# Two-layer encoder: latent and windowed attention, gated recurrence, product-key expert feed-forward

A Trainium2 kernel in raw Bass, and a series of changes to it. Each change is traced through the code, then its result is given.

The kernel runs `DEPTH` = 2 layers over 256 tokens, held as two 128-row blocks. In each layer the Tensor engine transposes the normalised input, projects it into `bank[0]` to `bank[3]`, and puts six recurrent groups into banks 4 to 7 through `lru_bank(j)`. The Vector engine copies three of those groups into the padded buffer `lxp`, convolves `lxp` into `xc`, and also does the rotary work, the row maxima and the recurrent scans. The Scalar engine does exponentials, roots, Gelu and many copies out of PSUM, and the Pool engine helps with splits and products. SBUF regions are shared by hand-placed buffers, and counting semaphores that grow over both layers, together with drains on an engine's own queue, order every reuse.

## The inputs

The reference program's inputs, by name, type and shape:

~~~text
x: float32 [1, 256, 1024]
positions: int32 [1, 256]
norm_mix: float32 [2, 1024]
w_in: float32 [2, 1024, 1696]
q_norm: float32 [2, 256]
w_uq: float32 [2, 256, 576]
kv_norm: float32 [2, 128]
w_ukv: float32 [2, 128, 768]
conv_w: float32 [2, 4, 384]
conv_b: float32 [2, 384]
lru_wa: float32 [2, 2, 6, 64, 64]
lru_ba: float32 [2, 2, 6, 64]
lru_wx: float32 [2, 2, 6, 64, 64]
lru_bx: float32 [2, 2, 6, 64]
lru_lambda: float32 [2, 2, 384]
swa_sink: float32 [2, 4]
grp_norm: float32 [2, 1024]
w_out: float32 [2, 1024, 1024]
norm_ffn: float32 [2, 1024]
peer_wq: float32 [2, 1024, 2048]
peer_subkeys: float32 [2, 2, 128, 128]
peer_u: float32 [2, 16384, 1024]
peer_v: float32 [2, 16384, 1024]
norm_final: float32 [1024]
~~~

## The kernel

This version passes the check below. Parts that the changes do not touch are left out, as marked.

~~~python
from contextlib import ExitStack
import numpy as np
import concourse.bass as bass
from concourse import mybir
EPS = 1e-6
NEG_BIG = -1e30
P = 128
D = 1024
DC = D // P
SEQ = 256
NT = SEQ // P
DEPTH = 2
H_MLA, NOPE, ROPE, V_MLA = 6, 64, 32, 64
QK = NOPE + ROPE
Q_RANK, KV_RANK = 256, 128
MLA_W = H_MLA * V_MLA
LRU_W = 384
LC = LRU_W // P
LRU_C = 8.0
HALO = 3
H_SWA, KV_SWA, HD = 4, 2, 64
SWA_W = H_SWA * HD
WINDOW = 128
IN_A = Q_RANK + KV_RANK + ROPE + SWA_W + 2 * KV_SWA * HD
IN_W = IN_A + 2 * LRU_W
# ... lines 26 to 28 left out
PH = 8
NK = 128
TOP = 16
SLOTS = PH * TOP
PA, PB = 3, 4
PAIRS = PA * TOP + (TOP - PA) * PB
GT = 8
HK = NK // 2
RAWS = 4
# ... lines 38 to 41 left out
ALU = mybir.AluOpType
ACT = mybir.ActivationFunctionType
AX = mybir.AxisListType
MAX_NEG = -3.0e38
ROUND = 1.5 * 2.0 ** 23
TWO_PI_1, TWO_PI_2 = 6.28125, 0.00193500518798828125
TWO_PI_3 = 2 * np.pi - TWO_PI_1 - TWO_PI_2
PI_IN = 3.1415925
C_ID, C_IOTA, C_INV, C_MASK = 0, 128, 256, 304
C_EPS = C_MASK + NT * SEQ
C_W = C_EPS + 1
NF = HD // 2 + ROPE // 2
V_NMIX, V_NFFN, V_QN, V_KVN, V_GRP = 0, 8, 16, 18, 19
V_CW, V_CB, V_BA, V_BX, V_LAM, V_SINK = 27, 39, 42, 48, 54, 60
V_W = 64
def encoder(nc, x_in, pos_in, const_in, vec_in, w_in, w_uq, w_ukv, w_lru, w_out, w_q, sub_k,
            peer_u, peer_v, norm_f, x_spill, gates_dram, out):
    ctx = ExitStack()
    with ctx:
        def sem(name):
            return ctx.enter_context(nc.semaphore(name))
        base_byte = -(-nc.sbuf_base // 32) * 32
        ctx.enter_context(nc.sbuf_tensor("arena", [P, 53200], F32))
        def at(name, word, shape, dt=F32):
            return nc.alloc_sbuf_tensor_at(name, shape, dt, offset=base_byte + 4 * word)
# ... lines 67 to 75 left out
        ARENA_A = 7744
        ARENA_B = ARENA_A + 32768
# ... lines 78 to 93 left out
        OUT_ORDER = (0, 1, 2, 6, 7, 3, 4, 5)
        wq_hi = [at(f"wq_hi{r}", ARENA_A + 16384 + D * w, [P, DC, P], F32R)
                 for r, w in enumerate(OUT_ORDER + (8, 9, 10))]
        WQ_RING = len(wq_hi)
# ... lines 98 to 108 left out
        act_g = at("act_g", ARENA_A + HK * SEQ, [P, HK * SEQ])
        lxp = at("lxp", ARENA_A, [P, LC, SEQ + HALO])
        xc = at("xc", ARENA_A + 784, [P, LC, SEQ])
        lr = at("lr", ARENA_A + 1552, [P, 2, LC, SEQ])
        li = at("li", ARENA_A + 3088, [P, 2, LC, SEQ])
        la = at("la", ARENA_A + 4624, [P, 2, LC, SEQ])
        lt = at("lt", ARENA_A + 6160, [P, 2, LC, SEQ])
        proj = at("proj", ARENA_B, [P, NT, IN_A])
        cT = at("cT", ARENA_B + 9280, [P, 3, SEQ])
        qkT = at("qkT", ARENA_B + 2624, [P, H_MLA, 2 * SEQ])
        vb = at("vb", ARENA_B + 5696, [P, NT, H_MLA, V_MLA])
        sT = at("sT", ARENA_B + 6464, [P, 6, SEQ])
        o = at("o", ARENA_B + 8000, [P, NT, MLA_W + SWA_W])
        pr = at("pr", ARENA_B + 9280, [P, 2, NT * SEQ])
        prT = at("prT", ARENA_B + 10304, [P, 2, 2 * SEQ])
        lg = at("lg", ARENA_B + 11328, [P, LC, SEQ])
        sw = at("sw", ARENA_B + 12096, [P, NT * SEQ])
        raw = at("raw", ARENA_B, [P, RAWS, D])
        x_back = at("x_back", ARENA_B, [P, NT, D])
        hl = [at(f"hl{s}", ARENA_B + 4096 + 2048 * s, [P, 2, D], F32R) for s in range(2)]
        ROUTE = ARENA_B + 8192
# ... lines 130 to 148 left out
        bank = [ctx.enter_context(nc.psum_tensor(f"bank{b}", [P, 512], F32)) for b in range(8)]
        ident = const[:, C_ID:C_ID + P]
        iota = const[:, C_IOTA:C_IOTA + NK]
        eps = const[:, C_EPS:C_EPS + 1]
# ... lines 153 to 168 left out
        ang_ready, trig = sem("ang_ready"), sem("trig")
        x_ready, rms_ready, xs_ready, xT_ps, xT_ready = (
            sem(n) for n in ("x_ready", "rms_ready", "xs_ready", "xT_ps", "xT_ready"))
        proj_ps, proj_a, proj_d, lru_ps, lx_ready, lg_ready = (
            sem(n) for n in ("proj_ps", "proj_a", "proj_d", "lru_ps", "lx_ready", "lg_ready"))
        c_rms, cn_ready, cT_ps, cT_ready, q_ps, kv_ps, q_nope, q_rope, kv_a, k_rope, s_rope = (
            sem(n) for n in ("c_rms", "cn_ready", "cT_ps", "cT_ready", "q_ps", "kv_ps", "q_nope", "q_rope",
                             "kv_a", "k_rope", "s_rope"))
        qk_ps, qk_ready, sT_ps, sT_ready = (sem(n) for n in ("qk_ps", "qk_ready", "sT_ps", "sT_ready"))
        lam_u, lam_ready, xc_ready, gates_ps, gates_ready, a_ready, b_root, b_ready = (
            sem(n) for n in ("lam_u", "lam_ready", "xc_ready", "gates_ps", "gates_ready", "a_ready",
# ... lines 180 to 194 left out
        def q0(lay, half):
            return (2 * lay + half) * 2 * HK
        def halves(lay, half):
            return 2 * lay + half
        NG = SEQ // GT
        GB = GT // 2
        U_LOW = (HK - NG) // 4
        TURNS = HK // 4
        EARLY = 12
        def lru_bank(j):
            c = j % LC
            return bank[4 + 2 * (j // LC) + c // 2][:, (c % 2) * SEQ:(c % 2 + 1) * SEQ]
        def mix_bank(j):
            b, w = (4 + j // 2, j % 2) if j < 3 else (6, j - 3)
            return bank[b][:, w * SEQ:(w + 1) * SEQ]
# ... lines 210 to 213 left out
        def _(sp):
# ... lines 215 to 218 left out
            for lay in range(DEPTH):
# ... lines 220 to 232 left out
                sp.dma_start(skT[:], sub_k[lay]).then_inc(s_sk, 16)
                sp.wait_ge(lru_ps, 6 * (lay + 1))
                sp.wait_ge(proj_ps, 4 * (lay + 1))
                sp.dma_start(wq[:, PH:], w_q[lay, :, PH:]).then_inc(s_wq1, 16)
# ... lines 237 to 242 left out
                for half in range(2):
                    for table, run in ((peer_u, 0), (peer_v, HK)):
                        first = 1 if half == 0 and run == 0 else 0
                        def turn(m):
                            for s in range(RAWS):
                                sp.wait_ge(lo_done, m * 4 + (q0(lay, half) + run + s - 3))
                                sp.dma_start(raw[:, s], table[lay, bass.ds(m * 4 + (half * HK + s), 1)]
                                             .rearrange("a p e -> p (a e)")).then_inc(ld_raw[s], 16)
                        def gates_in(m, g):
                            sp.dma_start(gates[:, bass.ds(m * (2 * GT * HK) + g * GT * HK, 2 * GT * HK)]
                                         .rearrange("p (g e) -> p g e", g=2),
                                         gates_dram[bass.ds(m * 2 + g, 2)].rearrange("g p e -> p g e")
                                         ).then_inc(gates_back, 16)
                        MID = TURNS // 2
# ... lines 257 to 292 left out
                sp.dma_start(out[:, n], xs[:, n]).then_inc(s_out[n], 16)
            for n in range(NT):
                sp.wait_ge(s_out[n], 16)
        @block.tensor
        def _(pe):
            mm = nc.tensor.matmul
            tr = nc.tensor.transpose
            def transpose_x(o_):
                for n in range(NT):
                    pe.wait_ge(xs_ready, 2 * o_ + n + 1)
                    for c in range(DC):
                        b, w = bank[4 + c // 2], (c % 2) * SEQ
                        last = tr(b[:, w + n * P:w + (n + 1) * P], xs[:, n, c * P:(c + 1) * P], ident)
                        if c % 2 and n:
                            last.then_inc(xT_ps, 1)
            pe.wait_ge(s_const, 16)
            for lay in range(DEPTH):
                transpose_x(2 * lay)
                pe.wait_ge(xhi_ready, DC * (2 * lay + 1))
                HALF = IN_A // 2
                for c in range(DC):
                    for p_, (wait, x_, w_) in enumerate(((wa_hi, x_hi, win_a_hi[c % 4]), (wa_lo, x_hi, win_a_lo[:, c]),
                                                         (None, xT_lo, win_a_hi[c % 4]))):
                        if wait is not None:
                            pe.wait_ge(wait, DC * lay + c + 1)
                        elif c % 2 == 0:
                            pe.wait_ge(xT_lo_ready, DC // 2 * lay + c // 2 + 1)
                        for n in range(NT):
                            for half in range(2):
                                last = mm(bank[2 * n + half][:, 0:HALF], x_[:, c, n * P:(n + 1) * P],
                                          w_[:, half * HALF:(half + 1) * HALF], start=c == 0 and p_ == 0,
                                          stop=c == DC - 1 and p_ == 2)
                                if p_ == 2 and c == DC - 1:
                                    last.then_inc(proj_ps, 1)
                    if c < DC - 1:
                        last.then_inc(wa_used, 1)
                pe.wait_ge(xT_ready, DC * (2 * lay + 1))
                pe.wait_ge(wb_hi, DC * (lay + 1))
                pe.wait_ge(wb_lo, DC * (lay + 1))
                for j in range(2 * LC):
                    for p_, (w_, x_) in enumerate(((win_b_hi, x_hi), (win_b_lo, x_hi), (win_b_hi, xT_lo))):
                        for c in range(DC):
                            last = mm(lru_bank(j), w_[:, c, j * P:(j + 1) * P], x_[:, c, :],
                                      start=c == 0 and p_ == 0, stop=c == DC - 1 and p_ == 2)
                    last.then_inc(lru_ps, 1)
                    if j == 3:
                        pe.wait_ge(cn_ready, lay + 1)
                        for k in range(3):
                            for n in range(NT):
                                last = tr(bank[k // 2][:, (k % 2) * SEQ + n * P:(k % 2) * SEQ + (n + 1) * P],
                                          proj[:, n, k * P:(k + 1) * P], ident)
                        last.then_inc(cT_ps, 1)
                pe.wait_ge(cT_ready, 3 * (lay + 1))
                pe.wait_ge(s_wuq, 16 * (lay + 1))
                W3 = 3 * QK
                for n in range(NT):
                    for half in range(2):
                        for c in range(2):
                            last = mm(bank[2 * n + half][:, 0:W3], cT[:, c, n * P:(n + 1) * P],
                                      wuq[:, c, half * W3:(half + 1) * W3], start=c == 0, stop=c == 1)
                        last.then_inc(q_ps, 1)
                pe.wait_ge(lx_ready, 3 * (lay + 1))
                pe.wait_ge(lg_ready, 3 * (lay + 1))
                pe.wait_ge(s_wukv, 16 * (lay + 1))
                W3 = 3 * (NOPE + V_MLA)
                for n in range(NT):
                    for half in range(2):
                        mm(bank[4 + 2 * n + half][:, 0:W3], cT[:, 2, n * P:(n + 1) * P],
                           wukv[:, half * W3:(half + 1) * W3], start=True, stop=True).then_inc(kv_ps, 1)
                pe.wait_ge(xc_ready, lay + 1)
                pe.wait_ge(s_lru, 32 * (lay + 1))
                for g in range(12):
# ... lines 365 to 368 left out
                    mm(bank[4 + (g // 2) % 4][:, (g % 2) * SEQ:(g % 2 + 1) * SEQ], wlru[:, g, :],
                       xc[:, g % LC, :], start=True, stop=True).then_inc(gates_ps, 1)
                pe.wait_ge(q_nope, 4 * (lay + 1))
                pe.wait_ge(q_rope, 4 * (lay + 1))
                pe.wait_ge(kv_a, 4 * (lay + 1))
                pe.wait_ge(k_rope, 2 * (lay + 1))
                for h in range(H_MLA):
                    if h >= 4:
                        pe.wait_ge(qk_ready, H_MLA * lay + h - 3)
                    for w, src in enumerate((qb, kb)):
                        for n in range(NT):
                            last = tr(bank[h % 4][0:QK, w * SEQ + n * P:w * SEQ + (n + 1) * P],
                                      src[:, n, h, :], ident)
                    last.then_inc(qk_ps, 1)
                def windowed_T(k):
# ... lines 384 to 388 left out
                    for j in (2 * k, 2 * k + 1):
                        for n in range(NT):
                            last = tr(bank[4 + k % 2][0:HD, (j % 2) * SEQ + n * P:(j % 2) * SEQ + (n + 1) * P],
                                      proj[:, n, SQ0 + j * HD:SQ0 + (j + 1) * HD], ident)
                    last.then_inc(sT_ps, 1)
                NH = H_MLA + H_SWA
                def scores(h):
                    if h == H_MLA:
                        pe.wait_ge(sT_ready, 3 * (lay + 1))
                    if h >= 2:
                        pe.wait_ge(p_ready, NH * lay + h - 1)
                    for n in range(NT):
                        if h < H_MLA:
                            q_, k_ = qkT[0:QK, h, n * P:(n + 1) * P], qkT[0:QK, h, SEQ:]
                        else:
                            g = h - H_MLA
                            q_, k_ = sT[0:HD, g, n * P:(n + 1) * P], sT[0:HD, H_SWA + g // 2, :]
                        last = mm(bank[h % 2][:, n * SEQ:(n + 1) * SEQ], q_, k_, start=True, stop=True)
                    last.then_inc(sc_ps, 1)
                def transpose_p(h):
                    pe.wait_ge(p_ready, NH * lay + h + 1)
                    if h >= 2:
                        pe.wait_ge(pt_ready, NH * lay + h - 1)
                    for kt in range(NT):
                        for n in range(NT):
                            last = tr(bank[2 + h % 2][:, (kt * NT + n) * P:(kt * NT + n + 1) * P],
                                      pr[:, h % 2, n * SEQ + kt * P:n * SEQ + (kt + 1) * P], ident)
                    last.then_inc(pt_ps, 1)
                def weigh_v(h):
                    pe.wait_ge(pt_ready, NH * lay + h + 1)
                    if h >= 2:
                        pe.wait_ge(o_done, NH * lay + h - 1)
                    for n in range(NT):
                        for kt in range(NT):
                            if h < H_MLA:
                                v_ = vb[:, kt, h, :]
                            else:
                                g = (h - H_MLA) // 2
                                v_ = proj[:, kt, SV0 + g * HD:SV0 + (g + 1) * HD]
                            last = mm(bank[6 + h % 2][:, n * HD:(n + 1) * HD],
                                      prT[:, h % 2, (kt * NT + n) * P:(kt * NT + n + 1) * P], v_,
                                      start=kt == 0, stop=kt == NT - 1)
                    last.then_inc(o_ps, 1)
                pe.wait_ge(qk_ready, H_MLA * lay + 5)
                scores(0)
                pe.wait_ge(qk_ready, H_MLA * (lay + 1))
                for h in range(NH):
                    if h + 1 < NH:
                        scores(h + 1)
                    if h == 0:
                        windowed_T(0)
                        windowed_T(1)
                    transpose_p(h)
                    if h:
                        weigh_v(h - 1)
                    if h == 1:
                        windowed_T(2)
                def mixed_T(blocks):
                    for j in blocks:
                        for n in range(NT):
                            last = tr(mix_bank(j)[:, n * P:(n + 1) * P],
                                      o[:, n, j * P:(j + 1) * P], ident)
                    last.then_inc(oT_ps, 1)
                pe.wait_ge(on_ready, 2 * lay + 1)
                mixed_T((0, 1, 2))
                weigh_v(NH - 1)
                def out_pass(n, half, k, p_):
                    c = OUT_ORDER[k]
                    x_ = mix_lo if p_ == 2 else mix_hi
                    w_ = wout_lo[:, c] if p_ == 1 else wout_hi[k]
                    return mm(bank[2 * n + half][:], x_[:, c, n * P:(n + 1) * P],
                              w_[:, half * 512:(half + 1) * 512], start=k == 0 and p_ == 0, stop=k == DC - 1 and p_ == 2)
# ... lines 461 to 471 left out
                for k in range(5):
# ... lines 473 to 478 left out
                    if k == 2:
                        pe.wait_ge(mix_a, 3 * (lay + 1))
                        pe.wait_ge(ones_ready, lay + 1)
                        pe.wait_ge(osq_ready, lay + 1)
                        for c in range(LC):
                            last = mm(osum, ones[:], lt[:, 0, c, :], start=c == 0, stop=c == LC - 1)
                        last.then_inc(osum_ps, 1)
                    if k == 1:
# ... lines 487 to 529 left out
                query(1, (2,))
                pe.wait_ge(xT_ready, DC * (2 * lay + 2))
                key_scores(0)
                for i in range(2, 2 * PH):
# ... lines 534 to 577 left out
                for half in range(2):
                    Q, G, H = q0(lay, half), halves(lay, half) * HK, lay * NG
# ... lines 580 to 584 left out
                    if half == 0:
                        pe.wait_ge(eg_ready, lay + 1)
                        for w in range(3):
                            for n in range(NT):
                                last = tr(bank[6 + w // 2][:, (w % 2) * SEQ + n * P:(w % 2) * SEQ + (n + 1) * P],
                                          eg[:, w, n].rearrange("p h s -> p (h s)"), ident)
                        last.then_inc(egT_ps, 1)
                        for s in range(4):
# ... lines 593 to 598 left out
                    V, R = Q + HK, halves(lay, half) * HK // 2
# ... lines 600 to 607 left out
        def _(act):
# ... lines 609 to 621 left out
            def copy_xT(o_, gain):
                for dst, ready in ((x_hi, xhi_ready), (xT, xT_ready)):
                    for b in (0, 2):
                        act.wait_ge(xT_ps, 4 * o_ + b + 1)
                        for c in (2 * b, 2 * b + 1):
                            af(dst[:, c, :], bank[4 + b][:, (c % 2) * SEQ:(c % 2 + 1) * SEQ], ACT.Copy,
                               scale=vec[:, gain + c:gain + c + 1]).then_inc(ready, 1)
            act.wait_ge(s_const, 16)
            for lay in range(DEPTH):
# ... lines 631 to 660 left out
                HALF = IN_A // 2
                for half in range(2):
                    act.wait_ge(proj_ps, 4 * lay + half + 1)
                    af(proj[:, 0, half * HALF:(half + 1) * HALF], bank[half][:, 0:HALF],
                       ACT.Copy).then_inc(proj_a, 1)
                act.wait_ge(proj_d, 2 * (lay + 1))
                act.drain()
                for w, (c0, c1) in enumerate(((0, Q_RANK), (Q_RANK, KR0))):
                    for n in range(NT):
                        af(xs[:, 0, 0:c1 - c0], proj[:, n, c0:c1], ACT.Square,
                           accum_out=stat[:, 4 + 2 * w + n:5 + 2 * w + n])
                        act.drain()
                af(stat[:, 8:10], stat[:, 4:6], ACT.Sqrt, bias=eps, scale=1.0 / Q_RANK)
                af(stat[:, 10:12], stat[:, 6:8], ACT.Sqrt, bias=eps, scale=1.0 / KV_RANK).then_inc(c_rms, 1)
                act.wait_ge(cT_ps, lay + 1)
                for j in range(3):
                    g = V_QN + j if j < 2 else V_KVN
                    af(cT[:, j, :], bank[j // 2][:, (j % 2) * SEQ:(j % 2 + 1) * SEQ], ACT.Copy,
                       scale=vec[:, g:g + 1]).then_inc(cT_ready, 1)
                def split_wo(k):
                    if k == 0:
                        act.wait_ge(s_wout, 16 * (lay + 1))
                    if k == 1:
                        act.wait_ge(lru_ps, 6 * (lay + 1))
                    if k == 3:
                        act.wait_ge(gates_ps, 12 * (lay + 1))
# ... lines 687 to 689 left out
                split_wo(0)
                for c in range(LC):
                    j = LC + c
                    act.wait_ge(lru_ps, 6 * (lay + 1))
                    af(lg[:, c, :], lru_bank(j), ACT.Gelu).then_inc(lg_ready, 1)
                split_wo(1)
                split_wo(2)
# ... lines 697 to 713 left out
                for h in range(H_MLA):
                    act.wait_ge(qk_ps, H_MLA * lay + h + 1)
                    af(qkT[0:QK, h, :], bank[h % 4][0:QK, :], ACT.Copy).then_inc(qk_ready, 1)
                act.wait_ge(lam_ready, lay + 1)
                def square_o(w, c0, c1):
                    for n in range(NT):
                        af(xs[:, 0, 0:c1 - c0], o[:, n, c0:c1], ACT.Square,
                           accum_out=stat[:, 164 + 2 * w + n:165 + 2 * w + n])
                        act.drain()
                def root_o(w, c0, c1):
                    af(stat[:, 168 + 2 * w:170 + 2 * w], stat[:, 164 + 2 * w:166 + 2 * w], ACT.Sqrt, bias=eps,
                       scale=1.0 / (c1 - c0)).then_inc(o_rms, 1)
                NH = H_MLA + H_SWA
                for h in range(NH):
                    act.wait_ge(negm, NH * lay + h + 1)
                    if h >= 2:
                        act.wait_ge(pt_ps, NH * lay + h - 1)
                    for n in range(NT):
                        src = bank[h % 2] if h < H_MLA else sw
# ... lines 733 to 745 left out
                    if h == 8:
                        act.wait_ge(o_done, NH * lay + H_MLA)
                        square_o(0, 0, MLA_W)
                root_o(0, 0, MLA_W)
                act.drain()
                af(lr[:], lr[:], ACT.Sqrt).then_inc(b_root, 1)
                act.wait_ge(oT_ps, 2 * lay + 1)
                for j in range(3):
                    af(mix_hi[:, j, :], mix_bank(j), ACT.Copy, scale=vec[:, V_GRP + j:V_GRP + j + 1])
                    af(mixT[:, j, :], mix_bank(j), ACT.Copy,
                       scale=vec[:, V_GRP + j:V_GRP + j + 1]).then_inc(mix_a, 1)
                act.wait_ge(o_done, NH * (lay + 1))
                square_o(1, MLA_W, MLA_W + SWA_W)
                root_o(1, MLA_W, MLA_W + SWA_W)
                act.wait_ge(osum_ps, lay + 1)
                af(lt[:, 1, 0, :], osum, ACT.Sqrt, bias=eps, scale=1.0 / LRU_W).then_inc(orms, 1)
# ... lines 762 to 777 left out
                def split_hi(s, q, ld):
                    act.wait_ge(ld_raw[s], ld)
                    if type(q) is not int or q > 1:
                        act.wait_ge(blk_done, q - 1)
                    af(hl[s % 2][:, 0], raw[:, s], ACT.Copy).then_inc(hi_done, 1)
                def hi_at(s, Q, m=None):
                    if m is None:
                        split_hi(s, Q + s, 4 * Q + 16)
                    else:
                        split_hi(s, m * 4 + (Q + s), m * 16 + (4 * Q + 16))
                def activate(s, q, i):
                    act.wait_ge(blk_done, q + 1)
                    af(act_g[:, bass.ds(i * SEQ, SEQ)], bank[4 + s % 2][:, 0:SEQ], ACT.Gelu).then_inc(gelu_done, 1)
# ... lines 791 to 800 left out
                def store_gates(s, g, n):
                    act.wait_ge(gate_ready, g * 2 + 2)
                    nc.scalar.dma_start(gates_dram[bass.ds(n, 1)].rearrange("a p e -> p (a e)"),
                                        gate_out[:, s % 2]).then_inc(gates_out[s % 2], 16)
                def split_p(s, pair, i, v_after):
                    act.wait_ge(pf_done, v_after)
                    act.wait_ge(blk_done, pair)
                    af(p_hl[:, s, 0], act_g[:, bass.ds(i * SEQ, 2 * SEQ)], ACT.Copy).then_inc(p_hi, 1)
                Q = q0(lay, 0)
# ... lines 810 to 820 left out
                for half in range(2):
                    Q, H = q0(lay, half), lay * NG
# ... lines 823 to 855 left out
                    V, R, F = Q + HK, halves(lay, half) * HK // 2, halves(lay, half) * TURNS
# ... lines 857 to 882 left out
        def _(dve):
            v = nc.vector
            cp, tt, ts, stt = v.tensor_copy, v.tensor_tensor, v.tensor_scalar, v.scalar_tensor_tensor
            def scale_x(o_):
                for n in range(NT):
                    dve.wait_ge(rms_ready, 2 * o_ + n + 1)
                    v.reciprocal(stat[:, 2 + n:3 + n], stat[:, 2 + n:3 + n])
                    dve.drain()
                    ts(xs[:, n, :], x[:, n, :], stat[:, 2 + n:3 + n], None, ALU.mult).then_inc(xs_ready, 1)
            def copy_xT(o_, gain):
                for dst, ready in ((x_hi, xhi_ready), (xT, xT_ready)):
                    for b in (1, 3):
                        dve.wait_ge(xT_ps, 4 * o_ + b + 1)
# ... lines 896 to 898 left out
            def rotate(out1, out2, src, trig_n, heads, half):
                c0 = 0 if half == HD // 2 else HD // 2
                shape = [P, heads, 2, half]
                a = ropeA[:, 0:heads * 2 * half].rearrange("p (h w d) -> p h w d", h=heads, w=2)
                b = ropeB[:, 0:heads * 2 * half].rearrange("p (h w d) -> p h w d", h=heads, w=2)
                cs, sn = (t[:, trig_n, c0:c0 + half].unsqueeze(1).unsqueeze(1).broadcast_to(shape)
                          for t in (cos, sin))
                tt(a, src, cs, ALU.mult)
                tt(b, src, sn, ALU.mult)
                dve.drain()
                tt(out1, a[:, :, 0], b[:, :, 1], ALU.subtract)
                r = tt(out2, a[:, :, 1], b[:, :, 0], ALU.add)
                dve.drain()
                return r
# ... lines 913 to 923 left out
            def angles():
                dve.wait_ge(s_pos, 16)
                dve.wait_ge(s_const, 16)
                cp(posf[:], posi[:])
                dve.drain()
                for n in range(NT):
# ... lines 930 to 944 left out
                dve.drain()
                cp(ang[:, 4], ang[:, 3]).then_inc(ang_ready, 1)
            for lay in range(DEPTH):
                def split_wa(c):
                    dve.wait_ge(wa_hi, DC * lay + c + 1)
                    tt(win_a_lo[:, c], win_a[:, c], win_a_hi[c % 4][:], ALU.subtract).then_inc(wa_lo, 1)
# ... lines 951 to 957 left out
                for k in range(DC // 2):
                    if k == 0:
                        dve.wait_ge(xT_ready, DC * (2 * lay + 1))
                        dve.drain()
                    w = slice(2 * k, 2 * k + 2)
                    tt(xT_lo[:, w], xT[:, w], x_hi[:, w], ALU.subtract).then_inc(xT_lo_ready, 1)
                for c in range(2 if lay else 0, DC):
                    split_wa(c)
                for c in range(DC):
                    dve.wait_ge(wb_hi, DC * lay + c + 1)
                    tt(win_b_lo[:, c], win_b[:, c], win_b_hi[:, c], ALU.subtract).then_inc(wb_lo, 1)
                if lay == 0:
                    angles()
                HALF = IN_A // 2
                for half in range(2):
                    dve.wait_ge(proj_ps, 4 * lay + 2 + half + 1)
                    cp(proj[:, 1, half * HALF:(half + 1) * HALF], bank[2 + half][:, 0:HALF]).then_inc(proj_d, 1)
                dve.wait_ge(c_rms, lay + 1)
                v.reciprocal(stat[:, 8:12], stat[:, 8:12])
                dve.drain()
                for w, (c0, c1) in enumerate(((0, Q_RANK), (Q_RANK, KR0))):
                    for n in range(NT):
                        last = ts(proj[:, n, c0:c1], proj[:, n, c0:c1], stat[:, 8 + 2 * w + n:9 + 2 * w + n],
                                  None, ALU.mult)
                last.then_inc(cn_ready, 1)
                dve.wait_ge(proj_a, 2 * (lay + 1))
                dve.wait_ge(trig, 2)
                for n in range(NT):
                    src = proj[:, n, SQ0:SV0].rearrange("p (h w d) -> p h w d", h=6, w=2)
                    rotate(src[:, :, 0], src[:, :, 1], src, n, 6, HD // 2).then_inc(s_rope, 1)
                for n in range(NT):
                    src = proj[:, n, KR0:KR0 + ROPE].rearrange("p (h w d) -> p h w d", h=1, w=2)
                    rotate(src[:, :, 0], src[:, :, 1], src, n, 1, ROPE // 2)
                    cp(kb[:, n, :, NOPE:], proj[:, n, KR0:KR0 + ROPE].unsqueeze(1)
                       .broadcast_to([P, H_MLA, ROPE])).then_inc(k_rope, 1)
                dve.wait_ge(lru_ps, 6 * (lay + 1))
                v.memset(lxp[:, :, 0:1], 0.0)
                v.memset(lxp[:, :, SEQ + 1:], 0.0)
                for c in range(LC):
                    cp(lxp[:, c, 1:SEQ + 1], lru_bank(c)).then_inc(lx_ready, 1)
                dve.drain()
                for k in range(HALO + 1):
                    for c in range(LC):
                        w_ = vec[:, V_CW + LC * k + c:V_CW + LC * k + c + 1]
                        src = lxp[:, c, k:k + SEQ]
                        if k == 0:
                            last = ts(xc[:, c], src, w_, vec[:, V_CB + c:V_CB + c + 1], ALU.mult, ALU.add)
                        else:
                            last = stt(xc[:, c], src, w_, xc[:, c], ALU.mult, ALU.add)
                    if k < HALO:
                        dve.drain()
                last.then_inc(xc_ready, 1)
                for n in range(NT):
                    for half in range(2):
                        dve.wait_ge(q_nope, 4 * lay + 2 * n + half + 1)
                        src = (bank[2 * n + half][:, 0:3 * QK].rearrange("p (h d) -> p h d", h=3)[:, :, NOPE:]
                               .rearrange("p h (w d) -> p h w d", w=2))
                        dst = qb[:, n, 3 * half:3 * half + 3, NOPE:]
                        rotate(dst[:, :, 0:ROPE // 2], dst[:, :, ROPE // 2:], src, n, 3,
# ... lines 1017 to 1038 left out
                ts(s8, s8, 0.5, None, ALU.mult).then_inc(lam_ready, 1)
                def copy_sT(k):
                    dve.wait_ge(sT_ps, 3 * lay + k + 1)
                    cp(sT[0:HD, 2 * k:2 * k + 2].rearrange("p a t -> p (a t)"),
                       bank[4 + k % 2][0:HD, :]).then_inc(sT_ready, 1)
                NH = H_MLA + H_SWA
                def row_max(h):
                    dve.wait_ge(sc_ps, NH * lay + h + 1)
                    nm = stat[:, 84 + 2 * h:86 + 2 * h]
                    mx = stat[:, 64 + 2 * h:66 + 2 * h]
                    if h < H_MLA:
                        v.reduce_max(mx, bank[h % 2][:].rearrange("p (n k) -> p n k", n=NT), AX.X)
                        dve.drain()
                        ts(nm, mx, -QK ** -0.5, None, ALU.mult).then_inc(negm, 1)
                    else:
                        if h > H_MLA:
                            dve.wait_ge(p_ready, NH * lay + h)
                        stt(sw[:], bank[h % 2][:], HD ** -0.5, const[:, C_MASK:C_MASK + NT * SEQ], ALU.mult, ALU.add)
                        dve.drain()
                        v.reduce_max(mx, sw[:].rearrange("p (n k) -> p n k", n=NT), AX.X)
                        dve.drain()
                        g = V_SINK + h - H_MLA
                        ts(nm, mx, vec[:, g:g + 1], -1.0, ALU.max, ALU.mult)
                        dve.drain()
                        ts(stat[:, 124 + 2 * h:126 + 2 * h], nm, vec[:, g:g + 1], None, ALU.add).then_inc(negm, 1)
                def copy_pT(h):
                    dve.wait_ge(pt_ps, NH * lay + h + 1)
                    if h >= 2:
                        dve.wait_ge(o_ps, NH * lay + h - 1)
                    cp(prT[:, h % 2, :], bank[2 + h % 2][:]).then_inc(pt_ready, 1)
                def norm_o(h):
                    dve.wait_ge(o_ps, NH * lay + h + 1)
                    s_ = stat[:, 104 + 2 * h:106 + 2 * h]
                    if h >= H_MLA:
                        tt(s_, s_, stat[:, 124 + 2 * h:126 + 2 * h], ALU.add)
                        dve.drain()
                    v.reciprocal(s_, s_)
                    dve.drain()
                    for n in range(NT):
                        last = ts(o[:, n, h * HD:(h + 1) * HD], bank[6 + h % 2][:, n * HD:(n + 1) * HD],
                                  stat[:, 104 + 2 * h + n:105 + 2 * h + n], None, ALU.mult)
                    last.then_inc(o_done, 1)
                def flat(t):
                    return t[:].rearrange("p d c t -> p (d c t)")
                def lru_scan(d):
                    dve.wait_ge(b_ready, lay + 1)
                    for c in range(LC):
                        if d == 0:
                            v.tensor_tensor_scan(lr[:, 0, c, :], la[:, 0, c, :], li[:, 0, c, :], 0.0,
                                                 ALU.mult, ALU.add)
                        else:
                            v.tensor_tensor_scan(lr[:, 1, c, ::-1], la[:, 1, c, ::-1], li[:, 1, c, ::-1], 0.0,
                                                 ALU.mult, ALU.add)
                def lru_out():
                    f = [lr[:, d].rearrange("p c t -> p (c t)") for d in range(2)]
                    tt(f[0], f[0], f[1], ALU.add)
                    dve.drain()
                    tt(f[0], f[0], lg[:].rearrange("p c t -> p (c t)"), ALU.mult)
                    dve.drain()
                    tt(lt[:, 0].rearrange("p c t -> p (c t)"), f[0], f[0], ALU.mult).then_inc(osq_ready, 1)
                row_max(0)
                for h in range(NH):
                    if h + 1 < NH:
                        row_max(h + 1)
                    if h == 0:
                        copy_sT(0)
                        copy_sT(1)
                    copy_pT(h)
                    if h:
                        norm_o(h - 1)
                    if h == 1:
                        copy_sT(2)
                def scale_o(w, c0, c1):
                    dve.wait_ge(o_rms, 2 * lay + w + 1)
                    r_ = stat[:, 168 + 2 * w:170 + 2 * w]
                    v.reciprocal(r_, r_)
                    dve.drain()
                    for n in range(NT):
                        last = ts(o[:, n, c0:c1], o[:, n, c0:c1], r_[:, n:n + 1], None, ALU.mult)
                    last.then_inc(on_ready, 1)
                scale_o(0, 0, MLA_W)
                norm_o(NH - 1)
                lru_scan(0)
                scale_o(1, MLA_W, MLA_W + SWA_W)
                lru_scan(1)
                dve.drain()
                lru_out()
                dve.wait_ge(oT_ps, 2 * (lay + 1))
                for j in (3, 4):
                    for dst in (mix_hi, mixT):
                        last = ts(dst[:, 3 + j, :], mix_bank(j), vec[:, V_GRP + 3 + j:V_GRP + 4 + j], None, ALU.mult)
                    last.then_inc(mix_d, 1)
                dve.wait_ge(orms, lay + 1)
                v.reciprocal(lt[:, 1, 0, :], lt[:, 1, 0, :])
                dve.drain()
                for c in range(LC):
                    for dst in (mix_hi, mixT):
                        last = stt(dst[:, 3 + c, :], lr[:, 0, c, :], vec[:, V_GRP + 3 + c:V_GRP + 4 + c],
                                   lt[:, 1, 0, :], ALU.mult, ALU.mult)
                    last.then_inc(mix_d, 1)
                for n in range(NT):
                    for half in range(2):
                        dve.wait_ge(out_ps, 4 * lay + 2 * n + half + 1)
                        w = x[:, n, half * 512:(half + 1) * 512]
                        last = tt(w, w, bank[2 * n + half][:], ALU.add)
                    last.then_inc(x_ready, 1)
                scale_x(2 * lay + 1)
                copy_xT(2 * lay + 1, V_NFFN)
                def split_lo(s, q):
                    dve.wait_ge(hi_done, q + 1)
                    tt(hl[s % 2][:, 1], raw[:, s], hl[s % 2][:, 0], ALU.subtract).then_inc(lo_done, 1)
# ... lines 1150 to 1163 left out
                def top_keys(i):
                    h, half = (i // 2 + PH // 2) % PH, i % 2
                    dve.wait_ge(ph_s, 16 * lay + i + 1)
                    tiles = [t.rearrange("p (n k) -> p n k", n=NT) for t in (score_bank[i % 4], tmp[:])]
                    top16(top_v[:, :, h, half], top_i[:, :, h, half], *tiles).then_inc(top1, 1)
                def top_pairs(i):
                    h = (i + PH // 2) % PH
                    dve.wait_ge(cand_ready, PH * lay + i + 1)
                    c_ = cand[:, i % 2]
                    top16(sc[:, :, h], ci[:, :, h], c_, c_).then_inc(top2, 1)
                dve.wait_ge(xhi_ready, DC * (2 * lay + 2))
                dve.wait_ge(xT_ready, 8 * (2 * lay + 2))
                dve.wait_ge(s_spill, 16 * (lay + 1))
                for k in range(DC // 2):
# ... lines 1178 to 1187 left out
                big = stat[:, 208:224]
                cp(big, s3[:, :, 0])
                dve.drain()
                tt(s3, s3, big.unsqueeze(2).broadcast_to([P, NT * PH, TOP]), ALU.subtract).then_inc(ge_in, 1)
                cif = ci[:].rearrange("p n h s -> p (n h s)")
                caf = ca[:].rearrange("p w n h s -> p w (n h s)")
                SKIP = PA * (TOP - PB)
# ... lines 1195 to 1197 left out
                ts(caf[:, 1], cif, 2, None, ALU.logical_shift_right)
                cp(tmp[:], cif)
                dve.drain()
                cp(cff, caf)
                dve.drain()
                stt(cff[:, 0], cff[:, 1], -float(SKIP // PB), cff[:, 0], ALU.add, ALU.max)
# ... lines 1204 to 1209 left out
                tt(cff[:, 1], b16, tmp[:], ALU.add)
                cp(top_f[:].rearrange("p n h w s -> p (n h w s)"), top_i[:].rearrange("p n h w s -> p (n h w s)"))
                dve.drain()
                shape = [P, NT, TOP, TOP]
# ... lines 1214 to 1235 left out
                def weigh(m):
                    a_ = act_g[:, bass.ds(m * (4 * SEQ), 4 * SEQ)].rearrange("p (i t) -> p i t", i=4)
                    tt(a_, a_, gates[:].rearrange("p (t i) -> p i t", i=HK)[:, bass.ds(m * 4, 4), :],
                       ALU.mult).then_inc(pf_done, 1)
                def split_p(s, pair, i):
                    dve.wait_ge(p_hi, pair + 1)
                    tt(p_hl[:, s, 1], act_g[:, bass.ds(i * SEQ, 2 * SEQ)], p_hl[:, s, 0],
                       ALU.subtract).then_inc(p_lo, 1)
# ... lines 1244 to 1247 left out
                for half in range(2):
                    Q, H = q0(lay, half), lay * NG
# ... lines 1250 to 1277 left out
                    V, R, F = Q + HK, halves(lay, half) * HK // 2, halves(lay, half) * TURNS
# ... lines 1279 to 1315 left out
        def _(pool):
            for lay in range(DEPTH):
# ... lines 1318 to 1321 left out
                def split_wo(k):
                    pool.wait_ge(wo_hi, DC * lay + k + 1)
                    c = OUT_ORDER[k]
                    nc.gpsimd.tensor_tensor(wout_lo[:, c], wout[:, c], wout_hi[k][:],
                                            ALU.subtract).then_inc(wo_lo, 1)
# ... lines 1327 to 1329 left out
                nc.gpsimd.tensor_tensor(two, two, xc[:].rearrange("p c t -> p (c t)").unsqueeze(1)
                                        .broadcast_to([P, 2, LC * SEQ]), ALU.mult)
                def split_mix(k):
                    if k < 3:
# ... lines 1334 to 1354 left out
                def split_lo(s):
                    pool.wait_ge(hi_done, q0(lay, 0) + s + 1)
                    nc.gpsimd.tensor_tensor(hl[s % 2][:, 1], raw[:, s % RAWS], hl[s % 2][:, 0],
                                            ALU.subtract).then_inc(lo_done, 1)
                def wq_split(i):
                    pool.wait_ge(wq_hi_ready, 2 * PH * lay + i + 1)
                    blk = (i + PH) % (2 * PH)
                    nc.gpsimd.tensor_tensor(wq_lo[:, blk], wq[:, blk], wq_hi[i % WQ_RING][:],
                                            ALU.subtract).then_inc(wq_lo_ready, 1)
# ... lines 1364 to 1387 left out
                def times_gate(s, g, t0):
                    pool.wait_ge(one_eq, g + 1)
                    nc.gpsimd.tensor_tensor(
                        one_i[:, s % 2], one_i[:, s % 2],
                        egT[:, 2, bass.ds(t0, GT)].unsqueeze(2).broadcast_to([P, GT, NK]),
                        ALU.mult).then_inc(one_i_ready, 1)
# ... lines 1394 to 1397 left out
def kernel(**inputs):
# ... lines 1399 to 1401 left out
    L = DEPTH
    def chunks(w, parts):
        return w.reshape(L, parts, P, -1).transpose(0, 2, 1, 3)
    def columns(v_):
        return v_.reshape(L, -1, P).transpose(0, 2, 1)
# ... lines 1407 to 1435 left out
    args = [nc.dram_tensor(k, v_.shape, mybir.dt.from_np(v_.dtype), kind="ExternalInput").ap()
            for k, v_ in arrays.items()]
    spill = nc.dram_tensor("x_spill_dram", (P, NT, D), F32, kind="Internal").ap()
    out = nc.dram_tensor("out_dram", (P, NT, D), F32, kind="ExternalOutput").ap()
    gates_dram = nc.dram_tensor("gates_dram", (SEQ // GT, P, GT * HK), F32, kind="Internal").ap()
# ... lines 1441 to 1445 left out
~~~

## The check

Each version is built for the chip and then run in the instruction-level simulator with its race detector on. The run must end, and the outputs must be finite and agree with the reference within bounds. A version can fail by a data race (a PSUM bank conflict among them), a semaphore race, a deadlock, NaN or inf, wrong values, a read of memory that it has not written, or a refusal by the build. The simulator fills memory that was never written with NaN and refuses most reads of bytes that still belong to an earlier tile.

## Change 1, to the kernel above

This one passes the check and is taken as given; a later change starts from it.

~~~diff
--- before.py
+++ after.py
@@ -980,6 +980,11 @@
                         last = ts(proj[:, n, c0:c1], proj[:, n, c0:c1], stat[:, 8 + 2 * w + n:9 + 2 * w + n],
                                   None, ALU.mult)
                 last.then_inc(cn_ready, 1)
+                dve.wait_ge(lru_ps, 6 * (lay + 1))
+                v.memset(lxp[:, :, 0:1], 0.0)
+                v.memset(lxp[:, :, SEQ + 1:], 0.0)
+                for c in range(LC):
+                    cp(lxp[:, c, 1:SEQ + 1], lru_bank(c)).then_inc(lx_ready, 1)
                 dve.wait_ge(proj_a, 2 * (lay + 1))
                 dve.wait_ge(trig, 2)
                 for n in range(NT):
@@ -990,12 +995,6 @@
                     rotate(src[:, :, 0], src[:, :, 1], src, n, 1, ROPE // 2)
                     cp(kb[:, n, :, NOPE:], proj[:, n, KR0:KR0 + ROPE].unsqueeze(1)
                        .broadcast_to([P, H_MLA, ROPE])).then_inc(k_rope, 1)
-                dve.wait_ge(lru_ps, 6 * (lay + 1))
-                v.memset(lxp[:, :, 0:1], 0.0)
-                v.memset(lxp[:, :, SEQ + 1:], 0.0)
-                for c in range(LC):
-                    cp(lxp[:, c, 1:SEQ + 1], lru_bank(c)).then_inc(lx_ready, 1)
-                dve.drain()
                 for k in range(HALO + 1):
                     for c in range(LC):
                         w_ = vec[:, V_CW + LC * k + c:V_CW + LC * k + c + 1]
@@ -1100,14 +1099,13 @@
                 for h in range(NH):
                     if h + 1 < NH:
                         row_max(h + 1)
-                    if h == 0:
-                        copy_sT(0)
-                        copy_sT(1)
                     copy_pT(h)
                     if h:
                         norm_o(h - 1)
-                    if h == 1:
-                        copy_sT(2)
+                    if 1 <= h < 4:
+                        copy_sT(h - 1)
+                    if h == 8:
+                        lru_scan(0)
                 def scale_o(w, c0, c1):
                     dve.wait_ge(o_rms, 2 * lay + w + 1)
                     r_ = stat[:, 168 + 2 * w:170 + 2 * w]
@@ -1117,12 +1115,11 @@
                         last = ts(o[:, n, c0:c1], o[:, n, c0:c1], r_[:, n:n + 1], None, ALU.mult)
                     last.then_inc(on_ready, 1)
                 scale_o(0, 0, MLA_W)
+                lru_scan(1)
+                dve.drain()
+                lru_out()
                 norm_o(NH - 1)
-                lru_scan(0)
                 scale_o(1, MLA_W, MLA_W + SWA_W)
-                lru_scan(1)
-                dve.drain()
-                lru_out()
                 dve.wait_ge(oT_ps, 2 * (lay + 1))
                 for j in (3, 4):
                     for dst in (mix_hi, mixT):
~~~

## Change 2, to the kernel above

~~~diff
--- before.py
+++ after.py
@@ -308,6 +308,7 @@
             pe.wait_ge(s_const, 16)
             for lay in range(DEPTH):
                 transpose_x(2 * lay)
+                pe.wait_ge(xT_ready, 8 * (2 * lay + 1))
                 pe.wait_ge(xhi_ready, DC * (2 * lay + 1))
                 HALF = IN_A // 2
                 for c in range(DC):
@@ -326,7 +327,6 @@
                                     last.then_inc(proj_ps, 1)
                     if c < DC - 1:
                         last.then_inc(wa_used, 1)
-                pe.wait_ge(xT_ready, DC * (2 * lay + 1))
                 pe.wait_ge(wb_hi, DC * (lay + 1))
                 pe.wait_ge(wb_lo, DC * (lay + 1))
                 for j in range(2 * LC):
@@ -335,13 +335,12 @@
                             last = mm(lru_bank(j), w_[:, c, j * P:(j + 1) * P], x_[:, c, :],
                                       start=c == 0 and p_ == 0, stop=c == DC - 1 and p_ == 2)
                     last.then_inc(lru_ps, 1)
-                    if j == 3:
-                        pe.wait_ge(cn_ready, lay + 1)
-                        for k in range(3):
-                            for n in range(NT):
-                                last = tr(bank[k // 2][:, (k % 2) * SEQ + n * P:(k % 2) * SEQ + (n + 1) * P],
-                                          proj[:, n, k * P:(k + 1) * P], ident)
-                        last.then_inc(cT_ps, 1)
+                pe.wait_ge(cn_ready, lay + 1)
+                for j in range(3):
+                    for n in range(NT):
+                        last = tr(bank[j // 2][:, (j % 2) * SEQ + n * P:(j % 2) * SEQ + (n + 1) * P],
+                                  proj[:, n, j * P:(j + 1) * P], ident)
+                last.then_inc(cT_ps, 1)
                 pe.wait_ge(cT_ready, 3 * (lay + 1))
                 pe.wait_ge(s_wuq, 16 * (lay + 1))
                 W3 = 3 * QK
@@ -429,9 +428,8 @@
                                       prT[:, h % 2, (kt * NT + n) * P:(kt * NT + n + 1) * P], v_,
                                       start=kt == 0, stop=kt == NT - 1)
                     last.then_inc(o_ps, 1)
-                pe.wait_ge(qk_ready, H_MLA * lay + 5)
+                pe.wait_ge(qk_ready, H_MLA * (lay + 1))
                 scores(0)
-                pe.wait_ge(qk_ready, H_MLA * (lay + 1))
                 for h in range(NH):
                     if h + 1 < NH:
                         scores(h + 1)
~~~

The change awaits all of `xT_ready` before the first projection, moves the `cT` transposes behind the whole `lru_bank` loop, and awaits all of `qk_ready` before `scores(0)`. Two things are to be checked: whether `xT_ready` reaches its count without any projection matmul having run, and whether nothing needed for `lru_ps` to reach `6 * (lay + 1)` depends on `cT_ps`.

`DC` is 1024 / 128 = 8, so the moved wait keeps its counts, 8 in layer 0 and 24 in layer 1. Between `transpose_x(2 * lay)` and the third pass of `c` = 0, PE raises nothing: `proj_ps` needs `p_ == 2 and c == DC - 1`, and `wa_used` follows all three passes. That third pass waits for `xT_lo_ready`, and Vector raises it only behind `dve.wait_ge(xT_ready, DC * (2 * lay + 1))`. The full count was therefore already needed before PE's first signal after the transposes, and the earlier wait withholds no signal from anyone.

The `lru_bank` loop now holds six groups of matmuls and no wait; `wb_hi` and `wb_lo` stand in front of it. Vector waits for every `wb_hi` and raises every `wb_lo` before it raises `cn_ready`, and PE's transposes await `cn_ready` before `cT_ps`. So `lru_ps` reaches 6 and 12 without `cT_ps`.

For `scores(0)`, all six `qk_ps` are issued ahead of the wait, and Scalar's six copies await only `qk_ps`, so `qk_ready` reaches `H_MLA * (lay + 1)`.

Verdict: it passes the check.

Result: the version passed the check.

## Change 3, to the kernel above

~~~diff
--- before.py
+++ after.py
@@ -995,7 +995,6 @@
                 v.memset(lxp[:, :, SEQ + 1:], 0.0)
                 for c in range(LC):
                     cp(lxp[:, c, 1:SEQ + 1], lru_bank(c)).then_inc(lx_ready, 1)
-                dve.drain()
                 for k in range(HALO + 1):
                     for c in range(LC):
                         w_ = vec[:, V_CW + LC * k + c:V_CW + LC * k + c + 1]
~~~

The change removes the Vector drain between the copies into `lxp` and the convolution that reads `lxp`. Two things are to be checked: whether the copies of `lru_bank(c)` into `lxp` are complete before the `k == 0` instructions read those columns, and whether the zeros that `v.memset` puts at the edges of `lxp` are complete before a tap reads them.

`cp(lxp[:, c, 1:SEQ + 1], lru_bank(c))` writes columns 1 to 256 of each chunk, and the `k == 0` instruction reads `lxp[:, c, 0:256]` on the same Vector queue. The copies raise `lx_ready`, which PE awaits and Vector does not. With the drain gone, no wait or drain lies between them. The Trainium skill's VectorE page says that issue order alone does not make a same-engine read-after-write safe, so the copies are unordered.

`v.memset(lxp[:, :, 0:1], 0.0)` writes column 0 of all three chunks and raises nothing. The first reader is `k == 0`, `c == 0`, which takes columns 0 to 255. The next drain, under `if k < HALO`, comes only after the three `k == 0` instructions. That first read races with the oldest writer, the memset of column 0. Columns 257 and 258 are first read at `k` = 2 and 3, behind drains.

The same page reports that one intervening Vector op removed the stale reads it measured, and four stand here. What is broken is the race detector's ordering rule.

Verdict: it fails with a data race.

Result: the version failed with a data race.

~~~text
RaceCondition: Single-core race (core 0)
READ(lxp_105) without proper synchronization with prior op WRITE(lxp_105) which is DVE instruction #76, but this READ is only synchronized with DVE instructions through #74.
Prior Instruction I-8207 : DVE Memset wait:S[lru_ps]>=6 out=[dt.float32@lxp_105_set:[[777, 128], [259, 3]]] mode=Const constant=0 
Current Instruction I-8212 : DVE TensorScalarPtr out=[dt.float32@xc_106_set:[[768, 128], [1, 256]]] in=[dt.float32@lxp_105_set:[[777, 128], [1, 256]], dt.float32@vec_52_set+27:[[64, 128], [1, 1]], dt.float32@vec_52_set+39:[[64, 128], [1, 1]]] op0=AluOpType.mult reverse0=False op1=AluOpType.add reverse1=False apply_transpose=False is_tensor_scalar_addr=False is_scalar_tensor_tensor=False is_tensor_tensor_scan=False negate_second_output=False 
~~~

## Change 4, to the kernel above

~~~diff
--- before.py
+++ after.py
@@ -980,6 +980,11 @@
                         last = ts(proj[:, n, c0:c1], proj[:, n, c0:c1], stat[:, 8 + 2 * w + n:9 + 2 * w + n],
                                   None, ALU.mult)
                 last.then_inc(cn_ready, 1)
+                dve.wait_ge(lru_ps, 6 * (lay + 1))
+                v.memset(lxp[:, :, 0:1], 0.0)
+                v.memset(lxp[:, :, SEQ + 1:], 0.0)
+                for c in range(LC):
+                    cp(lxp[:, c, 1:SEQ + 1], lru_bank(c)).then_inc(lx_ready, 1)
                 dve.wait_ge(proj_a, 2 * (lay + 1))
                 dve.wait_ge(trig, 2)
                 for n in range(NT):
@@ -990,12 +995,6 @@
                     rotate(src[:, :, 0], src[:, :, 1], src, n, 1, ROPE // 2)
                     cp(kb[:, n, :, NOPE:], proj[:, n, KR0:KR0 + ROPE].unsqueeze(1)
                        .broadcast_to([P, H_MLA, ROPE])).then_inc(k_rope, 1)
-                dve.wait_ge(lru_ps, 6 * (lay + 1))
-                v.memset(lxp[:, :, 0:1], 0.0)
-                v.memset(lxp[:, :, SEQ + 1:], 0.0)
-                for c in range(LC):
-                    cp(lxp[:, c, 1:SEQ + 1], lru_bank(c)).then_inc(lx_ready, 1)
-                dve.drain()
                 for k in range(HALO + 1):
                     for c in range(LC):
                         w_ = vec[:, V_CW + LC * k + c:V_CW + LC * k + c + 1]
~~~

The change moves the block that fills `lxp` from `lru_bank` ahead of the rotary work and drops the drain that followed it. Two things are to be checked: whether the drains inside `rotate` complete all writes of `lxp` before the convolution reads it, and whether `lru_ps` can reach `6 * (lay + 1)` while `s_rope` and `k_rope` are still outstanding.

Two memsets and three copies write `lxp` ahead of `dve.wait_ge(proj_a, 2 * (lay + 1))`. Four `rotate` calls follow, two for `s_rope` and two for `k_rope`, and each issues `dve.drain()` after its two products and again after `out1` and `out2`. The Trainium skill's PSUM page says a drain waits for the engine to go fully idle. Eight drains thus lie between the five writes and the `k == 0` reads; after the last one only the copy into `kb` is issued. The writes are complete when the convolution starts.

To raise `lru_ps` six times, PE passes the projection, then `xT_ready`, `wb_hi`, `wb_lo` and, at `j == 3`, `cn_ready`. Ahead of its `lru_ps` wait, Vector has seen the same `xT_ready` count, all four `proj_ps` of the layer and every `wb_hi`, and has raised eight `wb_lo` and the layer's `cn_ready`. PE awaits `k_rope` only before the `qk_ps` transposes, far behind `j` = 5. So `lru_ps` reaches 6 and 12 with the rotary work still outstanding.

`lx_ready` still rises by three a layer, so PE writes banks 4 to 7 again only after the copies.

Verdict: it passes the check.

Result: the version passed the check.

## Change 5, on top of change 2

~~~diff
--- before.py
+++ after.py
@@ -978,6 +978,11 @@
                         last = ts(proj[:, n, c0:c1], proj[:, n, c0:c1], stat[:, 8 + 2 * w + n:9 + 2 * w + n],
                                   None, ALU.mult)
                 last.then_inc(cn_ready, 1)
+                dve.wait_ge(lru_ps, 6 * (lay + 1))
+                v.memset(lxp[:, :, 0:1], 0.0)
+                v.memset(lxp[:, :, SEQ + 1:], 0.0)
+                for c in range(LC):
+                    cp(lxp[:, c, 1:SEQ + 1], lru_bank(c)).then_inc(lx_ready, 1)
                 dve.wait_ge(proj_a, 2 * (lay + 1))
                 dve.wait_ge(trig, 2)
                 for n in range(NT):
@@ -988,12 +993,6 @@
                     rotate(src[:, :, 0], src[:, :, 1], src, n, 1, ROPE // 2)
                     cp(kb[:, n, :, NOPE:], proj[:, n, KR0:KR0 + ROPE].unsqueeze(1)
                        .broadcast_to([P, H_MLA, ROPE])).then_inc(k_rope, 1)
-                dve.wait_ge(lru_ps, 6 * (lay + 1))
-                v.memset(lxp[:, :, 0:1], 0.0)
-                v.memset(lxp[:, :, SEQ + 1:], 0.0)
-                for c in range(LC):
-                    cp(lxp[:, c, 1:SEQ + 1], lru_bank(c)).then_inc(lx_ready, 1)
-                dve.drain()
                 for k in range(HALO + 1):
                     for c in range(LC):
                         w_ = vec[:, V_CW + LC * k + c:V_CW + LC * k + c + 1]
~~~

The change moves the block that fills `lxp` from `lru_bank` ahead of the rotary work and drops its trailing drain, with the `cT` transposes already behind the `lru_bank` loop. Two things are to be checked: whether `lru_ps` can reach `6 * (lay + 1)` without the rotary results, and whether a drain still separates the writes of `lxp` from the convolution's reads.

In the version it starts from, the loop `for j in range(2 * LC)` contains matmuls and `last.then_inc(lru_ps, 1)` but no wait. In front of it PE awaits the projection's inputs, then `wb_hi` and `wb_lo` at `DC * (lay + 1)`. When Vector reaches the moved `dve.wait_ge(lru_ps, 6 * (lay + 1))`, it has already seen the layer's fourth `proj_ps` and its eighth `wb_hi`, and has raised its eighth `wb_lo`. PE therefore runs all six groups with no rotary result. Its next wait, `cn_ready`, was raised just above the moved block.

The five writes of `lxp` are followed by four `rotate` calls, whose bodies each hold two `dve.drain()` lines, the second after the rotated outputs. The Trainium skill's PSUM page has a drain wait until the engine is idle, so eight such points separate the memsets and copies from `src = lxp[:, c, k:k + SEQ]`.

While Vector copies from banks 4 and 5, PE's `cT` transposes write banks 0 and 1 and its query matmuls banks 0 to 3. Bank 4 is rewritten only behind `lx_ready` at 3 a layer.

Verdict: it passes the check.

Result: the version passed the check.

## Change 6, on top of change 1

~~~diff
--- before.py
+++ after.py
@@ -980,11 +980,6 @@
                         last = ts(proj[:, n, c0:c1], proj[:, n, c0:c1], stat[:, 8 + 2 * w + n:9 + 2 * w + n],
                                   None, ALU.mult)
                 last.then_inc(cn_ready, 1)
-                dve.wait_ge(lru_ps, 6 * (lay + 1))
-                v.memset(lxp[:, :, 0:1], 0.0)
-                v.memset(lxp[:, :, SEQ + 1:], 0.0)
-                for c in range(LC):
-                    cp(lxp[:, c, 1:SEQ + 1], lru_bank(c)).then_inc(lx_ready, 1)
                 dve.wait_ge(proj_a, 2 * (lay + 1))
                 dve.wait_ge(trig, 2)
                 for n in range(NT):
@@ -995,6 +990,12 @@
                     rotate(src[:, :, 0], src[:, :, 1], src, n, 1, ROPE // 2)
                     cp(kb[:, n, :, NOPE:], proj[:, n, KR0:KR0 + ROPE].unsqueeze(1)
                        .broadcast_to([P, H_MLA, ROPE])).then_inc(k_rope, 1)
+                dve.wait_ge(lru_ps, 6 * (lay + 1))
+                v.memset(lxp[:, :, 0:1], 0.0)
+                v.memset(lxp[:, :, SEQ + 1:], 0.0)
+                for c in range(LC):
+                    cp(lxp[:, c, 1:SEQ + 1], lru_bank(c)).then_inc(lx_ready, 1)
+                dve.drain()
                 for k in range(HALO + 1):
                     for c in range(LC):
                         w_ = vec[:, V_CW + LC * k + c:V_CW + LC * k + c + 1]
~~~

The change moves the block that fills `lxp` back behind the rotary work and restores its trailing drain, leaving the later `copy_sT` and earlier `lru_scan` calls in place. Two things are to be checked: whether `lru_bank` stays unwritten until the three `lx_ready` increments of the layer, and whether the rotary work ahead of the block waits on nothing that itself needs `lx_ready`.

`lru_bank(0)` and `lru_bank(1)` are the halves of bank 4, and `lru_bank(2)` lies in bank 5. After `j` = 2, PE writes banks 6 and 7 for `j` = 3 to 5, banks 0 and 1 for the `cT` transposes, and banks 0 to 3 for the query matmuls. It then stops at `pe.wait_ge(lx_ready, 3 * (lay + 1))` before the first `wukv` matmul into bank 4. A single block raises `lx_ready` three times a layer, to 3 and 6, so the wait covers all three copies and the banks stay intact until then.

The rotary work awaits `proj_a` and `trig`. Scalar raises `proj_a` from `proj_ps`, which PE signals ahead of the recurrent loop. The kernel above, given as passing, keeps `dve.wait_ge(trig, 2)` ahead of its only `lx_ready` increments on this queue; if `trig` needed them, it could not end. Neither wait needs `lx_ready`.

`dve.drain()` after the copies completes the memsets and the copies before the `k == 0` reads of `lxp`.

Verdict: it passes the check.

Result: the version passed the check.
